# A change to a kernel

A Trainium2 kernel in raw Bass. Each change is traced through the code before it is run; then its result is given, and at the end why.

## The inputs

From the reference program:

~~~python
D_MODEL = 2048
BATCH = 1
SEQ = 256
DEPTH = 1
CHUNK = 64
Q_BLOCK = 128
ROPE_THETA = 500000.0
ROPE_FRACTION = 4
NORM_EPS = 1e-6
ATTN_HEAD_DIM = 128
ATTN_WIDTH = D_MODEL // 2
ATTN_HEADS = ATTN_WIDTH // ATTN_HEAD_DIM
ATTN_KV_HEADS = max(1, ATTN_HEADS // 4)
KV_WIDTH = ATTN_KV_HEADS * ATTN_HEAD_DIM
IDX_HEADS = 8
IDX_HEAD_DIM = 64
TOPK_MAX = 256
RWKV_HEAD_DIM = 64
RWKV_WIDTH = D_MODEL - ATTN_WIDTH
RWKV_HEADS = RWKV_WIDTH // RWKV_HEAD_DIM
DECAY_LORA = 64
ICLR_LORA = 64
GATE_LORA = 64
GN_EPS = 64e-5
MIX_WIDTH = ATTN_WIDTH + RWKV_WIDTH
D_FF = 5632
PROJ_SPLITS = (ATTN_WIDTH, KV_WIDTH, KV_WIDTH,
               IDX_HEADS * IDX_HEAD_DIM, IDX_HEAD_DIM, IDX_HEADS,
               RWKV_WIDTH, RWKV_WIDTH, RWKV_WIDTH,
               DECAY_LORA, ICLR_LORA, GATE_LORA)
PROJ_WIDTH = sum(PROJ_SPLITS)
kernel_name = 'hymba_dsa_rwkv7_macaron_block'
~~~

The reference program's inputs, by name, type and shape:

~~~text
x: float32 [1, 256, 2048]
ffn1_norm: float32 [1, 2048]
ffn1_w_gate: float32 [1, 2048, 5632]
ffn1_w_up: float32 [1, 2048, 5632]
ffn1_w_down: float32 [1, 5632, 2048]
mix_norm: float32 [1, 2048]
w_in: float32 [1, 2048, 5384]
w_out: float32 [1, 2048, 2048]
rwkv_mu_r: float32 [1, 1024]
rwkv_mu_k: float32 [1, 1024]
rwkv_mu_v: float32 [1, 1024]
rwkv_mu_w: float32 [1, 64]
rwkv_mu_a: float32 [1, 64]
rwkv_mu_g: float32 [1, 64]
rwkv_w0: float32 [1, 1024]
rwkv_w2: float32 [1, 64, 1024]
rwkv_a0: float32 [1, 1024]
rwkv_a2: float32 [1, 64, 1024]
rwkv_g2: float32 [1, 64, 1024]
rwkv_k_k: float32 [1, 1024]
rwkv_k_a: float32 [1, 1024]
rwkv_r_k: float32 [1, 16, 64]
rwkv_gn_gain: float32 [1, 1024]
rwkv_gn_bias: float32 [1, 1024]
ffn2_norm: float32 [1, 2048]
ffn2_w_gate: float32 [1, 2048, 5632]
ffn2_w_up: float32 [1, 2048, 5632]
ffn2_w_down: float32 [1, 5632, 2048]
final_norm: float32 [2048]
~~~

## The kernel

This version passes the check below. Parts that the changes do not touch are left out, as marked.

~~~python
from contextlib import ExitStack
import numpy as np
import concourse.bass as bass
from concourse import mybir
F32 = mybir.dt.float32
F32R = mybir.dt.float32r
ALU = mybir.AluOpType
ACT = mybir.ActivationFunctionType
AX = mybir.AxisListType
P = 128
D = 2048
S = 256
TB = S // P
F = 5632
COLS = 512
KD = D // P
KF = F // P
# ... lines 18 to 21 left out
SLOTS = 4
KT = 2
GD = KD // KT
GF = KF // KT
FC = F // COLS
DC = D // COLS
MIX_GROUPS = 11 * GD + DC * GD
# ... lines 29 to 72 left out
def build(nc, a, out):
    with ExitStack() as ctx:
# ... lines 75 to 81 left out
        def sem(name):
            return ctx.enter_context(nc.semaphore(name))
        UNIT = NT * S * 4
        arena = sb("arena", [P, 11 * UNIT // 4])
        xh = sb("xh", [P, KD, S], F32R)
        xl = sb("xl", [P, KD, S], F32R)
# ... lines 88 to 101 left out
        pcol = sb("pcol", [P, P])
        prow2 = sb("prow2", [2, P])
        pcol2 = sb("pcol2", [P, 2])
        squares = sb("squares", [P, TB, DC])
# ... lines 106 to 108 left out
        silu, act = stage[:, 0], stage[:, 1]
        quads = silu.rearrange("p b c -> p (b c)").rearrange("p (q m h j) -> p h m q j", q=4, m=4, h=TB)
        quads_out = silu.rearrange("p b c -> p (b c)").rearrange("p (q r) -> p q r", q=4)
        quads_in = act.rearrange("p b c -> p (b c)").rearrange("p (a r) -> p a r", a=4)
        landed = act.rearrange("p b c -> p (b c)").rearrange("p (a m h j) -> p h m a j", a=4, m=4, h=TB)
        def at(name, shape, where, unit=0, plus=0, dt=F32):
            return nc.alloc_sbuf_tensor_at(name, shape, dt, offset=address[where.name] + unit * UNIT + plus)
        KB = 1024
# ... lines 117 to 136 left out
        rows_of = at("rows_of", [P, TB, P], arena, 5, 4 * KB)
# ... lines 138 to 147 left out
        states = (at("state0", [P, NT, C], arena, 7), at("state1", [P, NT, C], arena, 7, 2 * KB))
        sa = at("sa", [P, RW], arena, 7, 4 * KB)
        hstat = at("hstat", [P, 3, S], arena, 8)
        b_tok = at("b_tok", [P, TB, RW], arena, 8)
        lora_g = at("lora_g", [P, RW], arena, 8, 4 * KB)
        nsys = at("nsys", [P, 1024], arena, 9)
        tinv = at("tinv", [P, 1024], arena, 9, 4 * KB)
        t_plain = at("t_plain", [P, 2 * RH, 32], arena, 9)
        xm = at("xm", [P, 2 * RH, 32], arena, 9, 4 * KB)
# ... lines 157 to 159 left out
        top8 = at("top8", [P, 8], arena, 10, 2 * KB)
        top = [at(f"top{i}", [P, 3 * AH], arena, 10, 2 * KB + 64 + 96 * i) for i in range(TB)]
        packed = at("packed", [P, 2, S], arena, 10, 3 * KB)
        rk = (at("rk0", [P, 4, S], arena, 10), at("rk1", [P, 4, S], stage))
        lora_gs = at("lora_gs", [P, 1, S], arena, 10, 5 * KB)
        lora_wa = at("lora_wa", [P, 1, S], arena, 10, 6 * KB)
        kr = at("kr", [P, 2, S], arena, 10, 6 * KB)
        subst = at("subst", [P, 1024], stage)
        vals = at("vals", [P, TB, S], stage)
        qi = at("qi", [P, 5, S], stage, plus=2 * KB)
        center = at("center", [P, P], stage, plus=7 * KB)
        bx0 = at("bx0", [P, 2 * RH, C], x)
        relu = at("relu", [P, 2, 4, S], arena, 2)
        att = ((at("att00", [P, 4, P], arena, 0), at("att01", [P, 4, S], arena, 0, 2 * KB)),
               (at("att10", [P, 4, P], xh), at("att11", [P, 4, S], xh, plus=2 * KB)))
        diag = ((at("diag00", [P, 4, P], arena, 0, 6 * KB), at("diag01", [P, 4, P], arena, 2, 6 * KB)),
                (at("diag10", [P, 4, P], xh, plus=6 * KB), at("diag11", [P, 4, P], xl, plus=6 * KB)))
        prob_t = ((at("prob_t00", [P, 1, 4, P], arena, 2), at("prob_t01", [P, 2, 4, P], arena, 2, 2 * KB)),
# ... lines 178 to 183 stand in the diff
        widx = sb("widx", [P, TB, IDX_HEADS])
        ka1 = sb("ka1", [P, NT])
        mu1 = sb("mu1", [P, 3 * NT])
# ... lines 187 to 192 stand in the diff
        psB = pb("psB", [P, TB, COLS])
        psT = pb("psT", [P, 2 * COLS])
        psM = pb("psM", [P, 2 * COLS])
        pA, pB = (ps[:, :, :].rearrange("p b c -> p (b c)") for ps in (psA, psB))
        pT, pM = psT[:, :], psM[:, :]
        PER = 2 * GD
        m0 = FC * PER + DC * GF
# ... lines 200 to 207 left out
        x_landed = [sem(f"x_landed{c}") for c in range(DC)]
# ... lines 209 to 214 left out
        xs_turned = sem("xs_turned")
        xh_ready = sem("xh_ready")
        xl_ready = sem("xl_ready")
        silu_ready = sem("silu_ready")
        act_ready = sem("act_ready")
# ... lines 220 to 225 stand in the diff
        gain_landed = sem("gain_landed")
        scaled_act = sem("scaled_act")
        scaled_dve = sem("scaled_dve")
        out_stored = sem("out_stored")
# ... lines 230 to 244 left out
        def load_group(sp, src, base, n, per, j, ncol=COLS):
            g = base + j
            slot = g % SLOTS
            if not (isinstance(n, int) and g + n * per < SLOTS):
# ... lines 249 to 251 left out
        def split_hi(base, n, per, j, ncol=COLS):
# ... lines 253 to 256 left out
            if not (isinstance(n, int) and g + n * per < SLOTS):
                nc.scalar.wait_ge(group_used, n * per + g - SLOTS + 1)
            nc.scalar.copy(whi[:, slot, :, 0:ncol], raw[:, slot, :, 0:ncol]).then_inc(hi_ready, 1)
        def split_lo(base, n, per, j, ncol=COLS):
# ... lines 261 to 263 left out
            if not (isinstance(n, int) and g + n * per < SLOTS):
                nc.vector.wait_ge(group_used, n * per + g - SLOTS + 1)
            nc.vector.tensor_tensor(wlo[:, slot, :, 0:ncol], raw[:, slot, :, 0:ncol],
                                    whi[:, slot, :, 0:ncol].bitcast(F32), ALU.subtract).then_inc(lo_ready, 1)
        def wait_group(base, n, per, j):
            nc.tensor.wait_ge(lo_ready, n * per + base + j + 1)
        def project_tokens(ps, h, l, base, n, per, j, k0, first, last, ncol=COLS):
            wait_group(base, n, per, j)
            slot = (base + j) % SLOTS
            for t in range(KT):
                for tb in range(TB):
                    tok = slice(tb * P, tb * P + P)
                    for p, (lhs, rhs) in enumerate(((h, whi), (h, wlo), (l, whi))):
                        mm = nc.tensor.matmul(ps[:, tb, 0:ncol], lhs[:, k0 + t, tok], rhs[:, slot, t, 0:ncol],
                                              start=(first and t == 0 and p == 0),
                                              stop=(last and t == KT - 1 and p == 2))
            mm.then_inc(group_used, 1)
        def rows(w, k0):
            return w[k0 * P:(k0 + KT) * P, :].rearrange("(t p) n -> p t n", p=P)
        def squares_act(f, c):
            if f == 0:
# ... lines 285 to 292 stand in the diff
        def root_act(f):
            nc.scalar.wait_ge(norm_step, 3 * f + 2)
            nc.scalar.activation(ss[:, f, 0:2], ss[:, f, 0:2], ACT.Sqrt).then_inc(root_ready, 1)
        def mean_dve(f):
            nc.vector.wait_ge(square_ready, TB * DC * (f + 1))
            nc.vector.tensor_reduce(ss[:, f, 0:2], squares[:, :, :], AX.X, ALU.add).then_inc(norm_step, 1)
            nc.vector.wait_ge(norm_step, 3 * f + 1)
            nc.vector.tensor_scalar(ss[:, f, 0:2], ss[:, f, 0:2], 1.0 / D, NORM_EPS, ALU.mult, ALU.add)\
                .then_inc(norm_step, 1)
        def inverse_dve(f):
            nc.vector.wait_ge(root_ready, f + 1)
            nc.vector.reciprocal(rstd[:, f, :], ss[:, f, 0:2]).then_inc(norm_step, 1)
# ... lines 305 to 310 stand in the diff
            return (psT, psM)[c % 2]
        def turn_x(f, c):
            if f == 0:
# ... lines 314 to 322 stand in the diff
            ps = turned_in(f, c)
            for t in range(QK):
                for tb in range(TB):
                    k = c * QK + t
# ... lines 327 to 335 stand in the diff
                g = f * KD + k
                mm = nc.scalar.activation(xh[:, k, :], ps[:, t * S:t * S + S], ACT.Copy, scale=pcol[:, g:g + 1])
# ... lines 338 to 343 stand in the diff
                g = f * KD + k
                mm = nc.vector.scalar_tensor_tensor(xl[:, k, :], ps[:, t * S:t * S + S], pcol[:, g:g + 1],
                                                    xh[:, k, :].bitcast(F32), ALU.mult, ALU.subtract)
            mm.then_inc(xl_ready, 1)
        def quads_store(sp, f, n):
# ... lines 349 to 354 left out
            sp.dma_start(quads_in, quads_dram.rearrange("q i a r -> (q i) a r")).then_inc(quads_landed, 16)
        def turned_tokens(arr, n, tb):
            return arr[:, bass.ds(n * 4, 4), tb * P:tb * P + P].rearrange("p m (a j) -> p m a j", a=4)
        def ffn_load(sp, f, base, w_gate, w_up, w_down):
            def chunk(n):
# ... lines 360 to 365 stand in the diff
                    if j == 2 and not (isinstance(n, int) and n == 0):
                        quads_load(sp, f, n - 1)
                    load_group(sp, rows(w_up, j * KT)[:, :, bass.ds(col, COLS)], base, n, PER, GD + j)
            chunk(0)
            if f == 1:
                sp.dma_start(fgain, a["final_norm"].rearrange("(o d) -> o d", o=1).to_broadcast([P, D]))\
                    .then_inc(gain_landed, 16)
            with sp.Fori(1, FC) as n:
                chunk(n)
            down = base + FC * PER
            def down_half(m, first):
                for j in range(2 * GF):
                    if first and j == 6:
# ... lines 379 to 389 stand in the diff
                if not (isinstance(n, int) and n == 0 and f == 0):
                    nc.scalar.wait_ge(act_ready, n + f * FC)
                if isinstance(n, int) and n == 0:
                    rstd_ready(nc.scalar, 2 * f)
                for tb in range(TB):
                    last = nc.scalar.activation(silu[:, tb, :], psA[:, tb, :], ACT.Silu, scale=rstd[:, 2 * f, tb:tb + 1])
# ... lines 396 to 401 left out
            def chunk(n, first):
                for j in range(PER):
                    if not (first and j < SLOTS):
                        split_hi(base, n, PER, j)
                    if first:
                        first_act(j)
                    if j == GD + SLOTS - 1:
                        if not first:
                            nc.scalar.wait_ge(quads_stored, n * 64 + 64 * f * FC)
                        silu_gate(n)
                    if j == GD + SLOTS and not first:
# ... lines 413 to 415 left out
            with nc.scalar.Fori(2, FC) as n:
                chunk(n, False)
            down = base + FC * PER
            for j in range(SLOTS):
                split_hi(down, 0, 2 * GF, j)
            for j in range(SLOTS, DC * GF):
                split_hi(down, 0, 0, j)
                if j == GD + SLOTS:
# ... lines 424 to 430 stand in the diff
                nc.vector.wait_ge(silu_ready, n + (f * FC + 1))
                nc.vector.wait_ge(group_used, n * PER + (base + PER))
                if not (isinstance(n, int) and n == 0 and f == 0):
                    nc.vector.wait_ge(hl_ready, n + f * FC)
                for tb in range(TB):
                    last = nc.vector.scalar_tensor_tensor(act[:, tb, :], psB[:, tb, :], rstd[:, 2 * f, tb:tb + 1],
                                                          silu[:, tb, :], ALU.mult, ALU.mult)
# ... lines 438 to 443 left out
            def turned_lo(n):
                nc.vector.wait_ge(hh_ready, n + (f * FC + 1))
                for tb in range(TB):
                    last = nc.vector.tensor_tensor(turned_tokens(hl, n, tb), landed[:, tb],
                                                   turned_tokens(hh, n, tb).bitcast(F32), ALU.subtract)
                last.then_inc(hl_ready, 1)
            def chunk(n, first):
                for j in range(PER):
                    if not (first and j < SLOTS):
                        split_lo(base, n, PER, j)
                    if j == SLOTS - 1 and not first:
                        gate_up(n - 1)
                        turn_quads(n - 1)
                    if first:
                        first_dve(j)
                    elif j == GD + SLOTS + 1:
# ... lines 460 to 462 left out
            with nc.vector.Fori(2, FC) as n:
                chunk(n, False)
            down = base + FC * PER
            for j in range(SLOTS):
                split_lo(down, 0, 2 * GF, j)
            gate_up(FC - 1)
            turn_quads(FC - 1)
            for c in range(DC):
                for j in range(GF):
                    if c or j >= SLOTS:
                        split_lo(down, 0, 0, c * GF + j)
                    if not c and j == GD + SLOTS + 1:
# ... lines 475 to 481 stand in the diff
        def add_down(f, down, c):
            nc.vector.wait_ge(group_used, down + (c + 1) * GF)
            ps = (psA, psB)[c % 2]
            nc.vector.scalar_tensor_tensor(x[:, :, c * COLS:(c + 1) * COLS], ps[:, :, :], 0.5,
                                           x[:, :, c * COLS:(c + 1) * COLS], ALU.mult, ALU.add)\
                .then_inc(x_added, 1)
        def gain_dve(c):
            if c == 0:
                nc.vector.wait_ge(gain_landed, 16)
            nc.vector.wait_ge(square_ready, TB * (3 * DC + c + 1))
            cols_ = slice(c * COLS, (c + 1) * COLS)
            tt(x[:, :, cols_], x[:, :, cols_], fgain[:, cols_].unsqueeze(1).to_broadcast([P, TB, COLS]), ALU.mult)\
# ... lines 494 to 498 left out
        def params_dve():
            nc.vector.wait_ge(params_turned, 2)
            nc.vector.tensor_copy(pcol2[:, :], psM[:, P:P + 2])
            nc.vector.tensor_copy(pcol[:, KD:P], psM[:, KD:P]).then_inc(params_ready, 1)
        def ffn_pe(f, base):
            def chunk(n, first):
                if not first:
                    nc.tensor.wait_ge(silu_ready, n + f * FC)
                for j in range(GD):
                    if first and j % 2 == 0:
                        if f == 0:
                            if j == 0:
                                turn_x(0, 0)
                                turn_x(0, 1)
                                turn_x(0, 2)
                        elif j == 2:
                            turn_x(2, 3)
                        nc.tensor.wait_ge(xl_ready, 4 * (2 * f) + j // 2 + 1)
                    project_tokens(psA, xh, xl, base, n, PER, j, j * KT, j == 0, j == GD - 1)
                    if first and f == 0 and j == 1:
                        turn_x(0, 3)
                if not first:
                    nc.tensor.wait_ge(act_ready, n + f * FC)
                elif f == 0:
                    turn_params()
                for j in range(GD):
                    project_tokens(psB, xh, xl, base, n, PER, GD + j, j * KT, j == 0, j == GD - 1)
            chunk(0, True)
            chunk(1, False)
            with nc.tensor.Fori(2, FC) as n:
                chunk(n, False)
            down = base + FC * PER
            nc.tensor.wait_ge(silu_ready, (f + 1) * FC)
            nc.tensor.wait_ge(hl_ready, (f + 1) * FC - 1)
            for c in range(DC):
                if c == 1:
                    nc.tensor.wait_ge(act_ready, (f + 1) * FC)
# ... lines 536 to 543 stand in the diff
                                   j == 0, j == GF - 1)
        FFN_GROUPS = FC * PER + DC * GF
        ki_col, wi_col, rkv_col = 2048, 2112, 2120
        lora_col = rkv_col + 3 * RW
        KI, WI, LORA = 0, 64, 72
# ... lines 549 to 559 left out
        def load_small(sp):
# ... lines 561 to 569 left out
            sp.wait_ge(x_added, DC)
            sp.dma_start(lora_w[0:64, :], a["rwkv_w2"]).then_inc(lora_landed, 16)
            sp.dma_start(lora_w[64:P, :], a["rwkv_a2"]).then_inc(lora_landed, 16)
        def load_in(sp, g0, g1):
            for g in range(g0, g1):
                c, j = g // GD, g % GD
# ... lines 576 to 581 stand in the diff
            for c in range(DC):
                sp.dma_start(x_dram[c], x[:, :, c * COLS:(c + 1) * COLS]).then_inc(x_stored, 16)
        def reload_x(sp):
            sp.wait_ge(x_stored, 16 * DC)
            full(sp, "ys", NCHUNK - 1)
            for c in range(DC):
# ... lines 588 to 591 left out
        def mix_load(sp):
# ... lines 593 to 598 left out
            load_out(sp, 2, DC * GD)
        def mix_pool(pool):
            full(pool, "kn", 0)
            stored(pool, "kn", 0)
# ... lines 603 to 606 left out
        def project_channels(ps, cts, base, n, per, j, k0, first, last):
            slot = (base + j) % SLOTS
            for i, ct in enumerate(cts):
                for t in range(KT):
                    for p, (w, h) in enumerate(((whi, xh), (wlo, xh), (whi, xl))):
                        mm = nc.tensor.matmul(ps[:, i * S:(i + 1) * S], w[:, slot, t, ct * P:(ct + 1) * P],
                                              h[:, k0 + t, :], start=(first and t == 0 and p == 0 and i % 2 == 0),
                                              stop=(last and t == KT - 1 and p == 2), skip_group_check=True)
            return mm
        def project_small_tokens(ps, at, step, col, width, base, j, k0, first, last):
            slot = (base + j) % SLOTS
            for t in range(KT):
                for tb in range(TB):
                    tok = slice(tb * P, tb * P + P)
                    for p, (h, w) in enumerate(((xh, whi), (xh, wlo), (xl, whi))):
                        mm = nc.tensor.matmul(ps[:, at + tb * step:at + tb * step + width], h[:, k0 + t, tok],
                                              w[:, slot, t, col:col + width],
                                              start=(first and t == 0 and p == 0 and tb == 0),
                                              stop=(last and t == KT - 1 and p == 2), skip_group_check=True)
            return mm
        def win_small():
            for j in range(GD):
                if j % 2 == 0:
                    if j == 2:
                        turn_x(1, 3)
                    nc.tensor.wait_ge(xl_ready, 4 + j // 2 + 1)
                project_tokens(psA, xh, xl, m0, 0, 0, j, j * KT, j == 0, j == GD - 1, SMALL)
        def spread_scale():
            T.wait_ge(rows_ready, 3)
            ps = fill("scale", 0)
# ... lines 637 to 669 left out
        def small_out():
# ... lines 671 to 673 left out
            for tb in range(TB):
                row = rstd[:, 1, tb:tb + 1]
                nc.scalar.activation(small_tok[:, tb, 0:64], psA[:, tb, KI:KI + 64], ACT.Copy, scale=row)
                nc.scalar.activation(small_tok[:, tb, 64:128], psA[:, tb, KI:KI + 64], ACT.Copy, scale=row)
                nc.scalar.activation(small_tok[:, tb, 128:320], psA[:, tb, LORA:LORA + 192], ACT.Copy, scale=row)
                last = nc.scalar.activation(widx[:, tb, :], psA[:, tb, WI:WI + IDX_HEADS], ACT.Copy,
                                            scale=widx_scale[:, tb:tb + 1])
            last.then_inc(in_read, 1)
        def scaled(out, tiles_):
            n = out.shape[1]
            return tt(out, tiles_, token_scale[:, :].unsqueeze(1).to_broadcast([P, n, S]), ALU.mult)
        def in_out(c):
            ps = (pA, pB)[c % 2]
            nc.vector.wait_ge(group_used, m0 + (c + 1) * GD)
            if c == 1:
                stored(nc.vector, "scale", 0)
# ... lines 690 to 694 left out
        def values_out():
# ... lines 696 to 698 left out
            for tb in range(TB):
                if tb == TB - 1:
                    need(A, "kr_out")
                last = A.activation(vals[:, tb, :], tiles(ps)[:, 2 + tb, :], ACT.Copy, scale=rstd[:, 1, tb:tb + 1])
# ... lines 703 to 728 left out
        rounds = [("scale", 0, T_), ("small", 0, M_), ("z", 0, T_), ("za", 0, M_), ("z", 1, T_), ("za", 1, M_),
# ... lines 730 to 737 left out
                  ("g", 1, M_), ("qk", 0, T_), ("qk", 1, M_), ("pt", 0, T_), ("pt", 1, M_), ("qk", 2, M_), ("pv", 0, T_),
                  ("qk", 3, M_), ("pt", 2, T_), ("pt", 3, M_), ("pv", 1, T_)]
        pair = {(name, i): ps for name, i, ps in rounds}
        number = {(name, i): n for n, (name, i, ps) in enumerate(rounds)}
        before = {name: sum(pair[other] == pair[name] and number[other] < number[name] for other in number)
                  for name in number}
# ... lines 744 to 754 left out
        def stored(eng, name, i):
            eng.wait_ge(round_read[pair[name, i]], before[name, i] + 1)
# ... lines 757 to 782 left out
        V, A, T = nc.vector, nc.scalar, nc.tensor
# ... lines 784 to 788 left out
        def vread(ins, name, i):
            read(ins, name, i)
            stored(nc.vector, name, i)
# ... lines 792 to 794 left out
        def aread(ins, name, i):
            read(ins, name, i)
            stored(nc.scalar, name, i)
        def head_rows(h):
            return slice(64 * (h % 2), 64 * (h % 2) + 64)
        def rope(arr, swap_buf, cosv, sinv, rows_, nt, mask, tag):
            vdone(V.stream_shuffle(swap_buf, arr, mask), tag + "_swapped")
            cb = cosv.unsqueeze(1).to_broadcast([rows_, nt, S])
            sb_ = sinv.unsqueeze(1).to_broadcast([rows_, nt, S])
            vdone(tt(swap_buf, swap_buf, sb_, ALU.mult), tag + "_sin")
            vdone(tt(arr, arr, cb, ALU.mult), tag + "_cos")
            vdone(tt(arr, arr, swap_buf, ALU.add), tag + "_roped")
# ... lines 807 to 832 left out
        def scores_dve(n):
# ... lines 834 to 836 left out
            stored(V, "idx", n)
            for m in range(4):
                h = 4 * i + m
                src = relu[:, n % 2, 2 * (h % 2) + (h % 4) // 2, 0:nk]
                if h == 0:
                    step = V.tensor_scalar(sc, src, widx[:, tb, 0:1], None, ALU.mult)
                else:
                    step = V.scalar_tensor_tensor(sc, src, widx[:, tb, h:h + 1], sc, ALU.mult, ALU.add)
# ... lines 845 to 848 left out
        def top_dve(tb, i0, i1):
# ... lines 850 to 853 left out
            if i1 == TOPK // 8:
                vdone(V.tensor_scalar(sc, sc, TAKEN, OFF, ALU.not_equal, ALU.mult), f"bias{tb}")
        def logits_dve(gr, tb):
# ... lines 857 to 860 left out
            vread(V.scalar_tensor_tensor(logits[:, :, :], ps[:, 0:4 * nk].rearrange("p (h k) -> p h k", k=nk),
                                         att_scale[:, tb:tb + 1], score[:, tb, 0:nk].unsqueeze(1).to_broadcast([P, 4, nk]),
                                         ALU.mult, ALU.add), "qk", n)
# ... lines 864 to 877 left out
        def diagonals_act(gr, tb):
            n = 2 * gr + tb
            need(A, f"recip{n}")
            for h in range(4):
                g = 2 * AH + 4 * gr + h
                last = A.activation(diag[gr][tb][:, h, :], ident, ACT.Copy, scale=top[tb][:, g:g + 1])
# ... lines 884 to 889 left out
        def by_block(arr):
            return arr.rearrange("p h (b q) -> p b h q", q=P)
        def attended(gr):
            return PAIRS[pair["pv", gr]].rearrange("p (b h q) -> p b h q", h=4, q=P)
        def attended_hi(gr):
            full(A, "pv", gr)
            adone(A.copy(by_block(mix_hi_at[0][:, 4 * gr:4 * gr + 4, :]), attended(gr)), f"att_hi{gr}")
        def attended_lo(gr):
            need(V, f"att_hi{gr}")
            step = tt(by_block(mix_lo_at[0][:, 4 * gr:4 * gr + 4, :]), attended(gr),
                      by_block(mix_hi_at[0][:, 4 * gr:4 * gr + 4, :]).bitcast(F32), ALU.subtract)
            vread(step, "pv", gr)
# ... lines 902 to 918 left out
        def attend_pe(gr):
            ps = fill("pv", gr)
            for tb in range(TB):
                stored(T, "pt", 2 * gr + tb)
# ... lines 923 to 927 left out
        def col(name, t):
            c = 3 * KD + NT * _CHANNELS.index("rwkv_" + name) + t
            return pcol[:, c:c + 1]
        def cols(name):
            c = 3 * KD + NT * _CHANNELS.index("rwkv_" + name)
            return pcol[:, c:c + NT]
        def chunks(arr):
            return arr[:, :, :].rearrange("p t (c s) -> p (t c) s", s=C)
        def lerp(arr, t0, n, tag, mus, rows_=P):
            part = arr[0:rows_, t0:t0 + n, :]
            diff = temp[0:rows_, 0:n, :]
            tt(diff[:, :, 1:S], part[:, :, 0:S - 1], part[:, :, 1:S], ALU.subtract)
            vdone(V.tensor_scalar(diff[:, :, 0:1], part[:, :, 0:1], -1.0, None, ALU.mult), tag + "_d")
            for t in range(n):
                last = V.scalar_tensor_tensor(part[:, t, :], diff[:, t, :], mus(t0 + t), part[:, t, :],
                                              ALU.mult, ALU.add)
            vdone(last, tag)
        def shifted(c):
            arr, name = ((k, "k"), (v, "v"), (r, "r"))[(c - 1) // 2]
            return arr, name, 4 * ((c - 1) % 2)
        def shift_act(c):
            arr, name, t0 = shifted(c)
            need(A, ("temp_zero", "k0", "k1", "v0", "v1", "r0")[c - 1])
            A.wait_ge(in_read, c + 1)
            for t in range(4):
                last = A.activation(temp[:, t, 1:S], arr[:, t0 + t, 0:S - 1], ACT.Copy, scale=col("mu_" + name, t0 + t))
            done(last, f"shift{c}")
        def lerp_dve(c):
            arr, name, t0 = shifted(c)
            need(V, f"shift{c}")
            m = NT * ("r", "k", "v").index(name) + t0
            for t in range(4):
                last = V.scalar_tensor_tensor(arr[:, t0 + t, :], arr[:, t0 + t, :], mu1[:, m + t:m + t + 1],
                                              temp[:, t, :], ALU.mult, ALU.add)
            vdone(last, f"{name}{(c - 1) % 2}")
        def mask_dve(name, i, dst, m):
            ps = full(V, name, i)
            vread(tt(dst[:, RH * i:RH * i + RH, :], ps[:, :].rearrange("p (j a) -> p j a", a=C),
                     mask2[:, m * C:(m + 1) * C].unsqueeze(1).to_broadcast([P, RH, C]), ALU.mult), name, i)
        def substitute(q0, q1):
            tv = tinv[:, :].rearrange("p (t s) -> p t s", s=32)
            nv = nsys[:, :].rearrange("p (t s) -> p s t", s=32)
            if q0 == 0:
                V.wait_ge(t_one, 1)
                stored(V, "sys", 0)
            for i in range(q0, q1):
# ... lines 974 to 977 left out
                tt(tmp, nv[:, i, i + 1:32].unsqueeze(2).to_broadcast(shape),
                   tv[:, i, 0:i + 1].unsqueeze(1).to_broadcast(shape), ALU.mult).then_inc(multiplied, 1)
# ... lines 980 to 986 left out
        def scan_state(c):
# ... lines 988 to 991 left out
            if c == 0:
                vread(tt(new[:, :, :], s3, ends, ALU.mult), "st", 0)
# ... lines 994 to 1204 left out
        def win_act():
# ... lines 1206 to 1260 left out
            A.wait_ge(x_stored, 16 * DC)
# ... lines 1262 to 1404 left out
        def bonus_dve(i):
            ps = full(V, "bonus", i)
            half = slice(4 * i, 4 * i + 4)
            vread(tt(bonus[:, half, :], tiles(ps), v[:, half, :], ALU.mult), "bonus", i)
        def normalised_dve(i):
            half = slice(4 * i, 4 * i + 4)
            ps = full(V, "vb", i)
            stored(V, "mean", i)
            vread(tt(y[:, half, :], y[:, half, :], tiles(ps), ALU.mult), "vb", i)
            need(V, "biased")
            vdone(tt(y[:, half, :], y[:, half, :], bonus[:, half, :], ALU.add), f"y_bonus{i}")
        def gated_dve(i):
            half = slice(4 * i, 4 * i + 4)
            ps = full(V, "g", i)
            vread(tt(y[:, half, :], y[:, half, :], tiles(ps), ALU.mult), "g", i)
        def rwkv_hi(i):
            half = slice(4 * i, 4 * i + 4)
            stored(A, "g", i)
            adone(A.copy(mix_hi_at[1][:, half, :], y[:, half, :]), f"mix_hi{i}")
        def rwkv_lo(i):
            half = slice(4 * i, 4 * i + 4)
            need(V, f"mix_hi{i}")
            vdone(tt(mix_lo_at[1][:, half, :], y[:, half, :], mix_hi_at[1][:, half, :].bitcast(F32),
                     ALU.subtract), f"mix_lo{i}")
# ... lines 1429 to 1471 left out
        def systems(name, arr, with_, blocks=(0, 1)):
            for blk in blocks:
                ps = fill(name, blk)
                for t in range(NT):
                    for par in range(2):
                        hs = slice(64 * par, 64 * par + 64)
                        for half in range(2):
                            c = 2 * blk + half
                            at = (par * NT + t) * C
                            mm = T.matmul(ps[64 * half:64 * half + 64, at:at + C], arr[hs, t, c * C:(c + 1) * C],
# ... lines 1482 to 1495 left out
        def turn_system():
            for i in range(2):
                stored(T, "b0", i)
# ... lines 1499 to 1521 left out
        def combine_first():
            stored(T, "plain", 0)
# ... lines 1524 to 1530 left out
        def combine_second():
            stored(T, "m1", 0)
            stored(T, "inv", 0)
# ... lines 1534 to 1557 left out
        def scan_sa_pe(c):
# ... lines 1559 to 1561 left out
            if c == 1:
                stored(T, "st", 0)
# ... lines 1564 to 1571 left out
        def scan_state_pe(c):
            half, blk = c % 2, c // 2
            hs = slice(64 * half, 64 * half + 64)
            if c:
                stored(T, "sa", c)
# ... lines 1577 to 1587 left out
        def scan_y_pe(c):
            half, blk = c % 2, c // 2
            hs = slice(64 * half, 64 * half + 64)
            if c:
                stored(T, "sa", c)
# ... lines 1593 to 1608 left out
        def win_pe():
# ... lines 1610 to 1642 left out
            for i in range(2):
                stored(T, "vt", i)
                stored(T, "k0", i)
# ... lines 1646 to 1658 left out
            stored(T, "m2", 0)
            for i in range(2):
                stored(T, "akv", i)
                stored(T, "at", i)
# ... lines 1663 to 1666 left out
            for i in range(2):
                stored(T, "bt", i)
                stored(T, "kt", i)
                stored(T, "sa0", i)
# ... lines 1671 to 1674 left out
            for i in range(2):
                stored(T, "gt", i)
# ... lines 1677 to 1691 left out
            for i in range(2):
                stored(T, "b1", i)
                stored(T, "k1", i)
# ... lines 1695 to 1712 left out
            for c in range(NCHUNK):
                stored(T, "ys", c)
# ... lines 1715 to 1733 left out
        def out_group(g):
            c, part, j = out_order[g]
            seen = [h for h in range(DC * GD) if out_order[h][0] == c]
            project_tokens((psA, psB)[c % 2], mix_hi_at[part], mix_lo_at[part], w0_out, 0, 0, g, j * KT,
                           g == seen[0], g == seen[-1])
        def out_pe():
            for g in range(DC * GD):
# ... lines 1741 to 1758 left out
                if g == 8:
                    stored(T, "pv", 0)
# ... lines 1761 to 1764 left out
                if g == 12:
                    attend_pe(1)
                    stored(T, "pv", 1)
                if g == 16:
# ... lines 1769 to 1784 stand in the diff
                V.wait_ge(x_back, 16 * DC)
                xc = x[:, :, c * COLS:(c + 1) * COLS]
                tt(xc, (psA, psB)[c % 2][:, :, :], xc, ALU.add).then_inc(x_added, 1)
            for g in range(15, DC * GD):
# ... lines 1789 to 1796 stand in the diff
            x_lo(2, 2)
            add(DC - 1)
            split_lo(base2, 0, PER, 3)
        def mix_load_all(sp):
            mix_load(sp)
        def mix_act():
# ... lines 1803 to 1805 left out
            x_hi(1, 3)
# ... lines 1807 to 1813 left out
        def mix_dve():
            for j in range(SLOTS - 1):
                split_lo(m0, 0, 0, j, SMALL)
            add_down(0, FC * PER, DC - 1)
            split_lo(m0, 0, 0, SLOTS - 1, SMALL)
            split_lo(m0, 0, 0, SLOTS, SMALL)
            x_lo(1, 3)
# ... lines 1821 to 1826 left out
            V.scalar_tensor_tensor(widx_scale[:, :], rstd[:, 1, :], IDX_SCALE, rstd[:, 1, :], ALU.mult, ALU.mult)\
                .then_inc(rows_ready, 1)
            V.tensor_scalar(att_scale[:, :], rstd[:, 1, :], ATT_SCALE, None, ALU.mult).then_inc(rows_ready, 1)
# ... lines 1830 to 1835 left out
        added_before_down = [0, 2 * DC]
# ... lines 1837 to 1840 left out
        def _(sp):
            xv = a["x"].rearrange("(b p) d -> p b d", p=P)
            for c in range(DC):
# ... lines 1844 to 1853 left out
            sp.wait_ge(out_stored, 16 * DC)
        @block.gpsimd
        def _(pool):
            n = KD
            for name in ("mix_norm", "ffn2_norm"):
                pool.dma_start(prow[n:n + KD, :], a[name].rearrange("(k p) -> k p", p=P)).then_inc(const_landed, 16)
                n += KD
# ... lines 1861 to 1868 left out
        def _(act):
            act.dma_start(consts[:, 0:P], a["consts"][:, 0:P]).then_inc(first_landed, 16)
            act.dma_start(prow[0:KD, :], a["ffn1_norm"].rearrange("(k p) -> k p", p=P)).then_inc(first_landed, 16)
# ... lines 1872 to 1876 left out
            x_hi(0, 0)
            split_hi(0, 0, PER, 0)
            x_hi(0, 1)
            split_hi(0, 0, PER, 1)
            split_hi(0, 0, PER, 2)
            x_hi(0, 2)
            split_hi(0, 0, PER, 3)
            x_hi(0, 3)
            ffn_act(0, 0, squares_first)
            mix_act()
            for j in range(SLOTS):
                split_hi(base2, 0, PER, j)
                if j == 1:
                    x_hi(2, 2)
            def squares_last(j):
                if j == SLOTS + 1:
                    x_hi(2, 3)
# ... lines 1894 to 1901 left out
            for c in (1, 3):
                act.wait_ge(gained, c + 1)
                for tb in range(TB):
                    xc = x[:, tb, c * COLS:(c + 1) * COLS]
                    last = nc.scalar.activation(xc, xc, ACT.Copy, scale=rstd[:, 3, tb:tb + 1])
                last.then_inc(scaled_act, 1)
        @block.vector
        def _(dve):
            dve.wait_ge(params_turned, 1)
            nc.vector.tensor_copy(pcol[:, 0:KD], psM[:, 0:KD]).then_inc(params_ready, 1)
            x_lo(0, 0)
            split_lo(0, 0, PER, 0)
            x_lo(0, 1)
            split_lo(0, 0, PER, 1)
            split_lo(0, 0, PER, 2)
            x_lo(0, 2)
            split_lo(0, 0, PER, 3)
            x_lo(0, 3)
# ... lines 1920 to 1928 left out
            def mean_second(j):
                if j == SLOTS + 1:
                    x_lo(2, 3)
# ... lines 1932 to 1937 left out
            add_down(1, base2 + FC * PER, DC - 1)
            mean_dve(3)
            gain_dve(DC - 1)
            inverse_dve(3)
            rstd_ready(dve, 3)
            dve.wait_ge(gained, DC)
            for c in (0, 2):
                for tb in range(TB):
                    xc = x[:, tb, c * COLS:(c + 1) * COLS]
                    last = nc.vector.tensor_scalar(xc, xc, rstd[:, 3, tb:tb + 1], None, ALU.mult)
                last.then_inc(scaled_dve, 1)
        @block.tensor
        def _(pe):
            pe.wait_ge(first_landed, 32)
            nc.tensor.transpose(psM[:, 0:KD], prow[0:KD, :], ident[0:KD, 0:KD]).then_inc(params_turned, 1)
# ... lines 1953 to 1966 left out
def kernel(**inputs):
# ... lines 1968 to 1973 left out
    for name, v in inputs.items():
        v = _np.ascontiguousarray(v)
        arrays[f"in_{name}"] = v
        args[name] = nc.dram_tensor(f"in_{name}", v.shape, _mybir.dt.from_np(v.dtype), kind="ExternalInput").ap()
    out = nc.dram_tensor("out", (1, S, D), F32, kind="ExternalOutput").ap()
# ... lines 1979 to 1981 left out
~~~

## The check

Each version is built for the chip and then run in the instruction-level simulator with its race detector on. The run must end, and the outputs must be finite and agree with the reference within bounds. A version can fail by a data race, a semaphore race, a deadlock, NaN or inf, wrong values, a read of memory that it has not written, or a refusal by the build. The simulator fills memory that was never written with NaN and refuses most reads of bytes that still belong to an earlier tile. The race detector takes semaphore waits and drains, with what follows from them, as order. Queue order serves between TensorE's matmuls and transposes, except in the row-tile case below; on another engine it does not order a compute instruction's write after an earlier compute instruction's read, whatever the distance. It also counts as data races, when nothing orders them, two engines on one PSUM bank and 32-partition quadrant, reads included; two matmuls from different row tiles of one tiling mode into one bank and quadrant; and two Pool instructions in which different Q7 cores both read or both write the same 16 partitions, the cores being counted from each operand's start partition. A wait on an engine's compute instruction covers its earlier compute instructions. Most reads of SBUF or PSUM bytes last written under another tensor's name are refused, padding included.

## Change 1, to the kernel above

~~~diff
--- before.py
+++ after.py
@@ -178,6 +178,8 @@
                   (at("prob_t10", [P, 1, 4, P], xl), at("prob_t11", [P, 2, 4, P], xl, plus=2 * KB)))
         mix_hi_at = (at("mix_hi0", [P, NT, S], arena, 5, dt=F32R), at("mix_hi1", [P, NT, S], arena, 6, dt=F32R))
         mix_lo_at = (at("mix_lo0", [P, NT, S], arena, 7, dt=F32R), at("mix_lo1", [P, NT, S], arena, 8, dt=F32R))
+        xq = [(at(f"xq{c}", [P, TB, COLS], arena, (1, 3, 4)[c]), at(f"xr{c}", [P, 1024], arena, (1, 3, 4)[c], 4 * KB))
+              for c in range(DC - 1)]
         token_scale = sb("token_scale", [P, S])
         widx_scale = sb("widx_scale", [P, TB])
         att_scale = sb("att_scale", [P, TB])
@@ -187,6 +189,7 @@
         pend = sb("pend", [P, NT * NCHUNK, 1])
         x_dram = nc.dram_tensor("x_dram", [DC, P, TB, COLS], F32, kind="Internal").ap()
         quads_dram = nc.dram_tensor("quads_dram", [4, 32, 4, 256], F32, kind="Internal").ap()
+        xq_dram = nc.dram_tensor("xq_dram", [2, DC, 4, 32, TB, 4, 128], F32, kind="Internal").ap()
         n_dram = nc.dram_tensor("n_dram", [4, 2 * RH, 32, 32], F32, kind="Internal").ap()
         t_dram = nc.dram_tensor("t_dram", [2, 4, 2 * RH, 32, 32], F32, kind="Internal").ap()
         psA = pb("psA", [P, TB, COLS])
@@ -220,6 +223,9 @@
         quads_ready = sem("quads_ready")
         quads_stored = sem("quads_stored")
         quads_landed = sem("quads_landed")
+        xq_ready = sem("xq_ready")
+        xq_stored = sem("xq_stored")
+        xq_landed = sem("xq_landed")
         hh_ready = sem("hh_ready")
         hl_ready = sem("hl_ready")
         x_added = sem("x_added")
@@ -285,8 +291,11 @@
                 nc.scalar.wait_ge(x_landed[c], 16)
             else:
                 nc.scalar.wait_ge(x_added, DC * (f - 1) + c + 1)
+            if f == 2 and c == 0:
+                stored(nc.scalar, "pv", 1)
             for tb in range(TB):
-                nc.scalar.activation(silu[:, tb, :], x[:, tb, c * COLS:(c + 1) * COLS], ACT.Square,
+                dump = psT[:, tb * COLS:(tb + 1) * COLS] if f else silu[:, tb, :]
+                nc.scalar.activation(dump, x[:, tb, c * COLS:(c + 1) * COLS], ACT.Square,
                                      accum_out=squares[:, tb, c:c + 1]).then_inc(square_ready, 1)
                 nc.scalar.wait_ge(square_ready, TB * (DC * f + c) + tb + 1)
         HALF = D // 2
@@ -305,6 +314,39 @@
         def rstd_ready(eng, f):
             eng.wait_ge(norm_step, 3 * f + 3)
         QK = 4
+        def xq_number(f, c):
+            return (DC - 1) * (f - 1) + c
+        def xq_tiles(f, c):
+            if f == 1:
+                return silu, act.rearrange("p b c -> p (b c)")
+            return xq[c][0][:, :, :], xq[c][1][:, :]
+        def turn_x_quads(f, c):
+            V = nc.vector
+            V.wait_ge(x_added, DC * (f - 1) + c + 1)
+            if xq_number(f, c):
+                V.wait_ge(xq_landed, 16 * xq_number(f, c))
+            into = xq_tiles(f, c)[0].rearrange("p b c -> p (b c)").rearrange("p (q h m j) -> p h m q j", q=4, m=4, h=TB)
+            for tb in range(TB):
+                last = V.transpose(into[:, tb], x[:, tb, c * COLS:(c + 1) * COLS])
+            last.then_inc(xq_ready, 1)
+        def xq_store(sp, f, c):
+            n = xq_number(f, c)
+            sp.wait_ge(xq_ready, n + 1)
+            out_of = xq_tiles(f, c)[0].rearrange("p b c -> p (b c)").rearrange("p (q h r) -> p q h r", q=4, h=TB)
+            for a_ in range(4):
+                for tb in range(TB):
+                    sp.dma_start(xq_dram[f - 1, c].rearrange("q i h a r -> a h i q r")[a_, tb],
+                                 out_of[32 * a_:32 * a_ + 32, :, tb]).then_inc(xq_stored, 16)
+        def xq_load(sp, f, c):
+            n = xq_number(f, c)
+            if f == 1 and c:
+                sp.wait_ge(xl_ready, DC * f + c)
+            sp.wait_ge(xq_stored, 128 * (n + 1))
+            sp.dma_start(xq_tiles(f, c)[1], xq_dram[f - 1, c].rearrange("q i h a r -> (q i) (h a r)")).then_inc(xq_landed, 16)
+        def x_quad(f, c, t):
+            return xq_tiles(f, c)[1].rearrange("p (b m j) -> p m b j", m=4, j=32)[:, t]
+        def by_quad(arr, k):
+            return arr[:, k, :].rearrange("p (b j) -> p b j", j=32)
         def turned_in(f, c):
             if f == 0 and c >= 2:
                 return (psB[:, :, :].rearrange("p b c -> p (b c)"), psT)[c - 2]
@@ -314,9 +356,7 @@
                 nc.tensor.wait_ge(x_landed[c], 16)
             else:
                 nc.tensor.wait_ge(x_added, DC * (f - 1) + c + 1)
-            if f:
-                nc.tensor.wait_ge(xl_ready, DC * f + c - 1)
-            elif c == 3:
+            if f == 0 and c == 3:
                 nc.tensor.wait_ge(xl_ready, 1)
             if f == 0 and c == 1:
                 nc.tensor.wait_ge(params_ready, 1)
@@ -327,9 +367,17 @@
                     mm = nc.tensor.transpose(ps[:, t * S + tb * P:t * S + tb * P + P], x[:, tb, k * P:k * P + P], ident)
             mm.then_inc(xs_turned, 1)
         def x_hi(f, c):
-            nc.scalar.wait_ge(xs_turned, DC * f + c + 1)
             if c == 0:
                 nc.scalar.wait_ge(params_ready, 1 + (f > 0))
+            if f and c < DC - 1:
+                nc.scalar.wait_ge(xq_landed, 16 * (xq_number(f, c) + 1))
+                for t in range(QK):
+                    k = c * QK + t
+                    g = f * KD + k
+                    mm = nc.scalar.activation(by_quad(xh, k), x_quad(f, c, t), ACT.Copy, scale=pcol[:, g:g + 1])
+                mm.then_inc(xh_ready, 1)
+                return
+            nc.scalar.wait_ge(xs_turned, DC + f if f else c + 1)
             ps = turned_in(f, c)
             for t in range(QK):
                 k = c * QK + t
@@ -338,6 +386,14 @@
             mm.then_inc(xh_ready, 1)
         def x_lo(f, c):
             nc.vector.wait_ge(xh_ready, DC * f + c + 1)
+            if f and c < DC - 1:
+                for t in range(QK):
+                    k = c * QK + t
+                    g = f * KD + k
+                    mm = nc.vector.scalar_tensor_tensor(by_quad(xl, k), x_quad(f, c, t), pcol[:, g:g + 1],
+                                                        by_quad(xh, k).bitcast(F32), ALU.mult, ALU.subtract)
+                mm.then_inc(xl_ready, 1)
+                return
             ps = turned_in(f, c)
             for t in range(QK):
                 k = c * QK + t
@@ -360,6 +416,8 @@
                 col = n * COLS
                 for j in range(SLOTS if f == 0 and isinstance(n, int) else 0, GD):
                     load_group(sp, rows(w_gate, j * KT)[:, :, bass.ds(col, COLS)], base, n, PER, j)
+                    if f == 1 and isinstance(n, int) and n == 0 and j == 2:
+                        xq_load(sp, 2, 2)
                     if j == 6 and not (isinstance(n, int) and n == 0):
                         quads_store(sp, f, n - 1)
                 for j in range(GD):
@@ -379,11 +437,22 @@
                         quads_store(sp, f, FC - 1)
                     if first and j == 10:
                         quads_load(sp, f, FC - 1)
+                    if f == 0 and first and j == GF + 8:
+                        xq_store(sp, 1, 0)
+                    if f == 0 and first and j == GF + 12:
+                        xq_load(sp, 1, 0)
+                    if f == 0 and not first and j % GF == 8:
+                        xq_store(sp, 1, 1 + j // GF)
+                    if f == 0 and not first and j % GF == 12:
+                        xq_load(sp, 1, 1 + j // GF)
                     col = (2 * m + j // GF) * COLS
                     load_group(sp, rows(w_down, (j % GF) * KT)[:, :, bass.ds(col, COLS)], down, m, 2 * GF, j)
             down_half(0, True)
-            with sp.Fori(1, DC // 2) as m:
-                down_half(m, False)
+            if f == 0:
+                down_half(1, False)
+            else:
+                with sp.Fori(1, DC // 2) as m:
+                    down_half(m, False)
         def ffn_act(f, base, first_act):
             def silu_gate(n):
                 nc.scalar.wait_ge(group_used, n * PER + (base + GD))
@@ -424,7 +493,7 @@
                     turned_hi(FC - 1)
                 if j > GF and j % GF == 2 * SLOTS - 1:
                     squares_act(2 * f + 1, j // GF - 1)
-                if f == 0 and j > GF and j % GF == 3 * SLOTS:
+                if f == 0 and j > GF and j % GF == 3 * SLOTS + 2:
                     x_hi(1, j // GF - 1)
         def ffn_dve(f, base, first_dve):
             def gate_up(n):
@@ -475,7 +544,9 @@
                         turned_lo(FC - 1)
                     if c and j == SLOTS - 1:
                         add_down(f, down, c - 1)
-                    if f == 0 and c and j == 3 * SLOTS + 1:
+                    if f == 0 and c and j == SLOTS:
+                        turn_x_quads(1, c - 1)
+                    if f == 0 and c and j == 3 * SLOTS + 3:
                         x_lo(1, c - 1)
                     if f == 1 and c and j == 3 * SLOTS - 1:
                         gain_dve(c - 1)
@@ -536,8 +607,6 @@
                 if c >= 2:
                     nc.tensor.wait_ge(x_added, added_before_down[f] + c - 1)
                 for j in range(GF):
-                    if f == 0 and c and j == 2 * SLOTS:
-                        turn_x(1, c - 1)
                     if c == 0 and j == (KF - 4) // KT:
                         nc.tensor.wait_ge(hl_ready, (f + 1) * FC)
                     project_tokens((psA, psB)[c % 2], hh, hl, down, 0, 0, c * GF + j, j * KT,
@@ -576,6 +645,10 @@
                 load_group(sp, in_rows(j * KT, in_col[c], in_col[c] + COLS), m0 + c * GD, 0, 0, j)
         def load_out(sp, g0, g1):
             for g in range(g0, g1):
+                if g in (21, 24, 31):
+                    xq_store(sp, 2, (21, 24, 31).index(g))
+                if g in (25, 28):
+                    xq_load(sp, 2, (25, 28).index(g))
                 c, part, j = out_order[g]
                 load_group(sp, rows(a["w_out"], (4 * part + j) * KT)[:, :, c * COLS:(c + 1) * COLS], w0_out, 0, 0, g)
         def spill_x(sp):
@@ -1769,16 +1842,14 @@
                     T.wait_ge(x_added, DC + 1)
                 if g == 24:
                     T.wait_ge(x_added, DC + 2)
-                if g in (18, 22, 30):
-                    turn_x(2, (18, 22, 30).index(g))
                 out_group(g)
         def out_act():
             for g in range(15, DC * GD):
                 split_hi(w0_out, 0, 0, g)
                 if g in (19, 23, 31):
                     squares_act(2, (19, 23, 31).index(g))
-                if g in (21, 25):
-                    x_hi(2, (21, 25).index(g))
+                if g in (23, 26):
+                    x_hi(2, (23, 26).index(g))
         def out_dve():
             def add(c):
                 V.wait_ge(group_used, w0_out + (14, 16, 24, 32)[c])
@@ -1789,8 +1860,9 @@
                 split_lo(w0_out, 0, 0, g)
                 if g in (17, 19, 27):
                     add((17, 19, 27).index(g))
-                if g in (22, 26):
-                    x_lo(2, (22, 26).index(g))
+                    turn_x_quads(2, (17, 19, 27).index(g))
+                if g in (24, 26):
+                    x_lo(2, (24, 26).index(g))
             split_lo(base2, 0, PER, 0)
             split_lo(base2, 0, PER, 1)
             split_lo(base2, 0, PER, 2)
~~~

### Trace

1. The diff, hunk by hunk:
 - Adds tiles `xq{c}` and `xr{c}` (4 KB each) in arena units 1, 3, 4.
 - Adds DRAM `xq_dram` [2,4,4,32,2,4,128].
 - Adds semaphores `xq_ready`, `xq_stored`, `xq_landed`.
 - `squares_act` dumps into psT instead of silu when f > 0, and waits for the read of pv 1 at f=2, c=0.
 - Adds helpers `turn_x_quads` (DVE), `xq_store` and `xq_load` (SP), and views.
 - `turn_x` loses the xl_ready wait for f > 0.
 - `x_hi` and `x_lo` read the quad tiles for f > 0, c < 3; for c = 3, x_hi waits xs_turned at DC+f.
 - `ffn_load` places `xq_load(2,2)` and the f=0 stores and loads, and unrolls the second down half.
 - `ffn_act` and `ffn_dve` move x_hi/x_lo and add turns.
 - `ffn_pe` and `out_pe` lose the PE turns for c < 3.
 - `load_out`, `out_act` and `out_dve` get the f=2 placements.

2. Does the layout give x transposed? The transpose works on 32x32 blocks. With column 128m+32q+i and token 32a+j of block h, partition 32a+i receives the value at q*256+h*128+m*32+j, which is what `"p (q h m j) -> p h m q j"` names. `xq_store` moves [32, 4, 128] to `"a h i q r"`[a,tb], also [32,4,128]. `xq_load` puts it at partition 32q+i, free offset h*512+a*128+m*32+j. `x_quad` takes m=t and b=4h+a, so b*32+j is the token. `by_quad` has the same [P,8,32] shape. The values and shapes are right, partitions come from dim 0 on the SBUF side, and the f32r output is written as before.

3. Counts. `xq_number` gives 0,1,2 for f=1 and 3,4,5 for f=2. Each store has 4*2 DMAs of 16, hence 128; each load adds 16; each turn adds 1 to xq_ready. The waits 128*(n+1), 16*(n+1) and n+1 agree. PE turns now number 4 for f=0, then one for f=1 and one for f=2, so `DC + f` gives 5 and 6, correct.

4. Phase f=1 by hand, GF=22. DVE at c=1, j=3 runs `add_down(0, down, 0)`; at j=4 it splits group 26 and runs `turn_x_quads(1,0)`, which waits x_added >= 1 and no xq_landed. SP reaches `xq_store(1,0)` at down group 30, before loading group 30. DVE needs only groups up to 26, already issued, so xq_ready 1 comes. SP at group 34 runs `xq_load(1,0)` with xq_stored >= 128 and only 128 issued. ACT reads it after group 36 (36%22=14), DVE after c=1, j=15, group 37.
 Next trip: DVE at c=2, j=4 waits xq_landed >= 16, and load 0 was issued at group 34. SP stores (1,1) at group 52. At group 56 it waits xl_ready >= 5, which is four from f=0 plus x_lo(1,0). It then waits xq_stored >= 256. Last trip: c=3, with store at group 74 and load at 78. Each load precedes the next store, so this phase advances.

5. Reuse of silu and act in f=1. Turn (1,0) writes silu after `turned_lo(FC-1)` on DVE, whose hh_ready wait follows the landed quads; the load waited for the store that read silu. `xq_load(1,0)` overwrites act after xq_ready 1, a DVE increment later than turned_lo; hh_ready covered ACT's read. The old Square dump into silu would have raced with these stores, and psT replaces it.

6. psT and the removed waits. The dump of squares_act(1,0) waits x_added >= 1 from DVE, after x_lo(0,3), the last DVE reader of psT; the ACT reader is covered by the xh_ready wait in that x_lo. turn_x(1,3) writes psM after x_added >= 4, past params_dve's psM reads. The wait it lost was for an alternation that no longer exists. The "scale" round writes psT only after rows_ready 3, which depends on rstd and so on the squares. At f=2, `stored(nc.scalar, "pv", 1)` orders the dump after the last printed psT round.

7. Phase f=2, same chain by hand. DVE in `out_dve`:
 - g=17: add(0), `turn_x_quads(2,0)`, n=3. It waits xq_landed >= 48, met by the three f=1 loads. xq_ready becomes 4.
 - g=19: add(1), `turn_x_quads(2,1)`, n=4. The line `V.wait_ge(xq_landed, 16 * xq_number(f, c))` asks for 64.
 The three earlier loads give 48, so 64 needs the fourth load, `xq_load(sp, 2, 0)`.

8. Where is that load issued? SP in `load_out`:
 - g=21: `xq_store(sp, 2, 0)` waits xq_ready >= 4, met; eight DMAs go out.
 - g=22, 23: weight groups. Each needs its slot freed by group g-4, at most group 19.
 - g=24: `xq_store(sp, 2, 1)` begins with `sp.wait_ge(xq_ready, n + 1)`, n=4, so 5.
 - g=25: `xq_load(sp, 2, 0)`.
 The fifth xq_ready comes only from turn (2,1), which DVE holds at xq_landed >= 64. The load that would give 64 stands behind SP's wait for 5. Does another place issue load (2,0)? The printed call sites are f=1 in the down halves, (25, 28) here, and `xq_load(sp, 2, 2)` in the later ffn_load. `load_out(sp, 2, DC * GD)` runs in one SP stream. None helps, and no timing opens the cycle.

9. Could the f=1 reasoning excuse it, since there the same wait passed? There the load of c came before the store of c+1; here stores are at 21, 24, 31 and loads at 25, 28, so store 1 precedes load 0. The f=2 tiles are separate for each c, so the landed wait is not even needed for space, but it is executed.

10. A second weakness at the same spot: load (2,0) waits xq_stored >= 512 after store (2,1) could bring up to 640. Per the Trainium skill's DMA page, DMAs in flight on one semaphore can fill each other's count. That would be a semaphore race if SP got past g=24; it never does.

11. Other places. Arena units 1, 3, 4 are overwritten at g=17 onward; their last readers are partly in lines left out, so nothing is claimed. `xq_load(2,2)` would follow store (2,2) at g=31 and is not reached.

12. Weighing. The cycle between DVE (xq_landed 64) and SP (xq_ready 5) is certain on every schedule. The semaphore race lies behind it, and nothing printed before it fails. The forecast is that the run should stop with DVE, SP, then ACT and PE waiting for ever in the output projection.

Verdict before the run: it deadlocks (chance of passing: 3 in 100).

### Result

The version deadlocked.

~~~text
DeadlockException: Deadlock detected!
simulate(): machine quiescent with 46 timeline(s) still parked — deadlock:
  core 0 I-11283: parked on SemWait { wait: SyncWait { sync_type: semaphore, id: 105, ant_name: Some("lo_ready"), wait_mode: sem_ge_imm, wait_value: Some(373), wait_reg: None }, receive_overhead_ns: 29 }
  core 0 I-113
~~~

## Trying a fix

Steps 7 and 8 found this cycle. Message's `lo_ready` 373 is likely output group 20: 264 + 88 + 20 + 1, the split behind DVE's held turn. The rest is cut. Issuing load 0 before store 1 also cures step 10, so `xq_landed` waits stay.

~~~diff
--- before.py
+++ after.py
@@ -646,8 +646,8 @@
         def load_out(sp, g0, g1):
             for g in range(g0, g1):
+                if g in (24, 28):
+                    xq_load(sp, 2, (24, 28).index(g))
                 if g in (21, 24, 31):
                     xq_store(sp, 2, (21, 24, 31).index(g))
-                if g in (25, 28):
-                    xq_load(sp, 2, (25, 28).index(g))
                 c, part, j = out_order[g]
                 load_group(sp, rows(a["w_out"], (4 * part + j) * KT)[:, :, c * COLS:(c + 1) * COLS], w0_out, 0, 0, g)
~~~

SP reaches group 24 with DVE's split 19 done, waits only for 512 on `xq_stored`, and issues load 0. Its 64 frees turn 1, then store 1; load 1 at group 28 gives 80 before turn 2 and store 2 at 31. Each load now waits before the next store is issued, so no count is filled early. The remaining risk is a race over arena units 1, 3 and 4 or psM, whose users are partly left out. Passing is likely. Chance of passing: 77 in 100.

The patched version passed the check.

The run confirms that issuing load 0 before store 1 opens the cycle; it was not run on a chip. The patch cures the fault and keeps the change. DVE's turn 1 stood behind the landing of chunk 0's load already in the change; what the patch adds is that SP waits for store 0 to land before it issues store 1. Limiting the turn's landed wait to f=1 is another place, but alone it leaves step 10's hazard. The reading of 373 guessed at the left-out `w0_out` line.

## Why change 1 failed

A wait can end only if an increment it needs can come without that wait: here each of the two waits had its missing increment issued behind the other one. The rule comes from the code's program order on SP and DVE. Before the change PE turned these chunks into PSUM, so SP was no part of the chain. A chip would hang too, since the same semaphore waits are in its program; not run.

The trace in hindsight. The forecast was right, and steps 7 and 8 decided it. The deadlocked run got through the f=1 chain of step 4, as far as the output projection. It did not settle the count hazard of step 10, because the wait for 512 stands behind the stuck g=24. The patched version does not have that hazard: the wait for 512 now comes before the DMAs of store 1 are issued, and load 1 and its wait for 640 come before store 2. Step 9 had named the order that f=1 keeps, and the patched version gives it to f=2. Step 11 rightly left the arena lifetimes open, because their last readers are partly in left-out lines; the patched version keeps those placements and passed.

To carry over. When one helper with a cumulative semaphore count is called in two phases, write out each queue's store, load and turn order for each phase; an order of load before next store in one phase does not carry over to another where the next store comes first.
